# A change to a kernel

A Trainium2 kernel in raw Bass. Each change is traced through the code before it is run; then its result is given, and at the end why.

## The inputs

From the reference program:

~~~python
D_MODEL = 2048
BATCH = 1
SEQ = 256
DEPTH = 2
CHUNK = 64
N_MEM = 256
HEAD_DIM = 64
A_HEADS = 16
A_LEFT_CHUNKS = 8
A_BAND = (A_LEFT_CHUNKS + 1) * CHUNK
REL_CLIP = 128
B_HEADS = 16
B_KV_HEADS = 2
B_GROUP = B_HEADS // B_KV_HEADS
B_WINDOW = 128
B_LEFT_CHUNKS = B_WINDOW // CHUNK - 1
ROPE_THETA = 10000.0
A_W = A_HEADS * HEAD_DIM
B_QW = B_HEADS * HEAD_DIM
B_KW = B_KV_HEADS * HEAD_DIM
ATT_IN = 3 * A_W + B_QW + 2 * B_KW
ATT_OUT = A_W + B_QW
D_RNN = D_MODEL
RNN_BLOCKS = 16
RNN_BLOCK_W = D_RNN // RNN_BLOCKS
RNN_CONV = 4
LRU_C = 8.0
XA_HEADS = 4
XA_HEAD_DIM = 128
XA_W = XA_HEADS * XA_HEAD_DIM
D_FF = 5632
FFN_CONV = 3
EPS = 1e-6
N_ATT = (DEPTH + 1) // 2
N_REC = DEPTH // 2
kernel_name = "hybrid_chunked_relpos_swa_sink_rglru_convffn"
~~~

The reference program's inputs, by name, type and shape:

~~~text
x: float32 [1, 256, 2048]
mem: float32 [1, 256, 2048]
att_norm: float32 [1, 2048]
att_w_in: float32 [1, 2048, 4352]
att_a_qnorm: float32 [1, 64]
att_a_knorm: float32 [1, 64]
att_a_relbias: float32 [1, 16, 257]
att_b_qnorm: float32 [1, 64]
att_b_knorm: float32 [1, 64]
att_b_sinks: float32 [1, 16]
att_w_out: float32 [1, 2048, 2048]
rec_norm: float32 [1, 2048]
rec_w_in: float32 [1, 2048, 4096]
rec_conv_w: float32 [1, 4, 2048]
rec_conv_b: float32 [1, 2048]
rec_gate_a_w: float32 [1, 16, 128, 128]
rec_gate_a_b: float32 [1, 2048]
rec_gate_x_w: float32 [1, 16, 128, 128]
rec_gate_x_b: float32 [1, 2048]
rec_lambda: float32 [1, 2048]
rec_w_out: float32 [1, 2048, 2048]
mem_norm: float32 [2048]
xa_norm: float32 [2, 2048]
xa_wq: float32 [2, 2048, 512]
xa_wkv: float32 [2, 2048, 1024]
xa_qnorm: float32 [2, 128]
xa_knorm: float32 [2, 128]
xa_wo: float32 [2, 512, 2048]
ffn_norm: float32 [2, 2048]
ffn_w_up: float32 [2, 2048, 11264]
ffn_conv_w: float32 [2, 3, 11264]
ffn_conv_b: float32 [2, 11264]
ffn_w_down: float32 [2, 5632, 2048]
~~~

## The kernel

This version passes the check below. Parts that the changes do not touch are left out, as marked.

~~~python
import concourse.bass as bass
from concourse import mybir
from contextlib import ExitStack
import numpy as np
P = 128
D_MODEL, SEQ, N_MEM = 2048, 256, 256
KT = D_MODEL // P
TT = SEQ // P
CHUNK, HEAD_DIM = 64, 64
A_HEADS, B_HEADS, B_KV_HEADS, REL_CLIP = 16, 16, 2, 128
XA_HEADS, XA_DIM = 4, 128
XA_W = XA_HEADS * XA_DIM
A_W = A_HEADS * HEAD_DIM
D_FF = 5632
FT = D_FF // P
# ... lines 16 to 18 left out
SLOTS = 4
UE = 1024
COLS = 512
NEG = -1e30
U_FULL = KT // 2
U_BLOCK = KT // 4
U_XA_OUT = XA_HEADS // 4
U_DOWN = FT // 4
N_BLOCKS = D_MODEL // (2 * P)
N_TOK = 8 * U_FULL + U_FULL // 2
N_MEMP = 4 * U_FULL
N_OUT = N_BLOCKS * U_BLOCK
# ... lines 31 to 38 stand in the diff
        self.sem, self.n, self.i, self.per, self.at = sem, 0, None, 0, 0
    def mark(self, ins):
        ins.then_inc(self.sem, 1)
        self.n += 1
        return self.n
    def need(self, eng, n):
        eng.wait_ge(self.sem, n if self.i is None else n + self.i * self.per)
    def link(self, eng, ins):
        self.need(eng, self.mark(ins))
    def enter(self, i, per):
        self.i, self.per, self.at = i, per, self.n
# ... lines 50 to 52 left out
def trunk(nc, t):
    F, R = mybir.dt.float32, mybir.dt.float32r
    ALU, ACT, X = mybir.AluOpType, mybir.ActivationFunctionType, mybir.AxisListType.X
    ctx = ExitStack()
    with ctx:
# ... lines 58 to 69 left out
        def sem(name):
            return ctx.enter_context(nc.semaphore(name))
        xT = sb("xT", [KT, SEQ])
        XG = top[0]
        xg_hl = sb("xg_hl", [KT, 2, SEQ], R)
        xg_hi, xg_lo = xg_hl[:, :, 0, :], xg_hl[:, :, 1, :]
# ... lines 76 to 78 left out
        AR = top[0]
        a_hl = sb("a_hl", [FT, 2, SEQ], R)
# ... lines 81 to 83 left out
        FFN = top[0]
        u_buf = sb("u_buf", [4, SEQ + 2])
        y_buf = sb("y_buf", [4, SEQ])
        kmem = [at("kmem0", FFN, [XA_HEADS, N_MEM]), sb("kmem1", [XA_HEADS, N_MEM])]
# ... lines 88 to 90 left out
        rb = at("rb", top[0], [TT, P])
        sq = sb("sq", [SEQ])
        r_bc = sb("r_bc", [SEQ])
        ident = sb("ident", [P])
        ones = sb("ones", [P])
        gains = sb("gains", [7, KT])
# ... lines 97 to 100 left out
        hgain = sb("hgain", [6])
# ... lines 102 to 135 left out
        xq = at("xq", R1, [XA_HEADS, SEQ])
        xq_sq = at("xq_sq", R1 + 4096, [XA_HEADS, SEQ])
# ... lines 138 to 140 left out
        x_sq = {name: y_buf if name == "down0" else at(f"x_sq_{name}", R2 + 20480, [4, SEQ])
# ... lines 142 to 152 left out
        cross = at("cross", AR + size([FT - 1, 2, SEQ]), [2, SEQ])
        ps = ctx.enter_context(nc.psum_tensor("ps", [P, 8, COLS], F))
        raw_full = [sem(f"raw_full{s}") for s in range(SLOTS)]
        hi_done, lo_done, pe_unit = sem("hi_done"), sem("lo_done"), sem("pe_unit")
        gains_in, table_in, mem_in, bias_in = sem("gains_in"), sem("table_in"), sem("mem_in"), sem("bias_in")
        x_in = [sem(f"x_in{i}") for i in range(len(X_PARTS) - 1)]
        gate_w_in, fconv_in = sem("gate_w_in"), sem("fconv_in")
        ones_ready, rope_ready, bias_ok = sem("ones_ready"), sem("rope_ready"), sem("bias_ok")
        mem_hi, mem_lo, xg_h, xg_l = sem("mem_hi"), sem("mem_lo"), sem("xg_h"), sem("xg_l")
        xsq_ready, xsq_used, acc_ready, ssq_ps = sem("xsq_ready"), sem("xsq_used"), sem("acc_ready"), sem("ssq_ps")
        var_ready, rtok_ready = sem("var_ready"), sem("rtok_ready")
        rb_ready, rbc_ps, rbc_ready = sem("rb_ready"), sem("rbc_ps"), sem("rbc_ready")
        tok_free, mem_free, ysq_ready, yvar_ready = sem("tok_free"), sem("mem_free"), sem("ysq_ready"), sem("yvar_ready")
        yrq_ready, yn_ready, yT_ps, yT_done = sem("yrq_ready"), sem("yn_ready"), sem("yT_ps"), sem("yT_done")
        s_even, s_ps, s_used, nmax_ready = sem("s_even"), sem("s_ps"), sem("s_used"), sem("nmax_ready")
        exp_done, prob_ready, bv2_ready = sem("exp_done"), sem("prob_ready"), sem("bv2_ready")
# ... lines 169 to 175 stand in the diff
        g_ready, g_hi, g_lo = sem("g_ready"), sem("g_hi"), sem("g_lo")
        pad_ready, rtap_done, tap_ready, xr_ready = sem("pad_ready"), sem("rtap_done"), sem("tap_ready"), sem("xr_ready")
        cross_ready, u_scaled, c_scaled, g_scaled = sem("cross_ready"), sem("u_scaled"), sem("c_scaled"), sem("g_scaled")
        gates_ps, r_ready, i_ready, t_ready = sem("gates_ps"), sem("r_ready"), sem("i_ready"), sem("t_ready")
        a_ready, sqrt_ready, ix_ready, m_ready = sem("a_ready"), sem("sqrt_ready"), sem("ix_ready"), sem("m_ready")
        u_ready, h_ready, gp_ready = sem("u_ready"), sem("h_ready"), sem("gp_ready")
        ry_ready, ry_hi, ry_lo = sem("ry_ready"), sem("ry_hi"), sem("ry_lo")
        sp_exp, sp_done = sem("sp_exp"), sem("sp_done")
        out_done = sem("out_done")
        chains = {n: Chain(sem(f"{n}_self")) for n in ("act", "dve", "pool")}
        first = {}
# ... lines 187 to 193 left out
        fblock = {}
# ... lines 195 to 199 left out
        cblock = {"up0": 0, "rec": FT, "up1": FT + 16}
        ATT, MEM, XA0, FFN0, REC, XA1, FFN1 = range(7)
        GAIN = {MEM: 0, ATT: 1, REC: 2, XA0: 3, XA1: 4, FFN0: 5, FFN1: 6}
        XG_BEFORE = {ATT: 0, XA0: KT, FFN0: 2 * KT, REC: 3 * KT, XA1: 4 * KT, FFN1: 5 * KT}
# ... lines 204 to 224 left out
        def split_hi(act, c, i=None, per=0):
            s = c % SLOTS
            act.wait_ge(raw_full[s], times(16 * (c // SLOTS + 1), i, 16 * (per // SLOTS)))
            if c >= SLOTS:
                act.wait_ge(pe_unit, times(c - SLOTS + 1, i, per))
            nc.scalar.activation(w_hi[:, s, :], raw[:, s, :], ACT.Copy).then_inc(hi_done, 1)
        def split_lo(dve, c, i=None, per=0):
            s = c % SLOTS
            dve.wait_ge(hi_done, times(c + 1, i, per))
            nc.vector.tensor_tensor(w_lo[:, s, :], raw[:, s, :], w_hi[:, s, :].bitcast(F),
                                    ALU.subtract).then_inc(lo_done, 1)
        def feature_unit(pe, c, k0, nk, hi, lo, bank, start, stop, middle=None):
# ... lines 237 to 246 left out
        def pair_part(pe, c, k0, ks, x, bank, start, stop, i=None, per=0, ready=None, done=True):
# ... lines 248 to 262 left out
            if done:
                last.then_inc(pe_unit, 1)
        def pair_unit(pe, c, k0, x, bank, start, stop, i=None, per=0, ready=None):
            pair_part(pe, c, k0, range(4), x, bank, start, stop, i, per, ready)
        def sum_part(pe, c, ks, x, bank, ready, done=True):
            s = c % SLOTS
            pe.wait_ge(lo_done, c + 1)
            for k in ks:
                ready(k)
                for m in range(2):
                    w = slice((2 * k + m) * P, (2 * k + m + 1) * P)
                    for q, (a, b) in enumerate(((w_hi, 0), (w_hi, 1), (w_lo, 0))):
                        last = nc.tensor.matmul(ps[:, bank + m, 0:SEQ], a[:, s, w], x[:, k, b, :],
                                                start=k == 0 and q == 0, stop=k == XA_HEADS - 1 and q == 2)
            if done:
                last.then_inc(pe_unit, 1)
        def token_unit(pe, c, k0, nk, hi, lo, bank, start, stop):
            s, n = c % SLOTS, UE // nk
            pe.wait_ge(lo_done, c + 1)
            for k in range(nk):
                for tt in range(TT):
                    tok, w = slice(tt * P, tt * P + P), slice(k * n, k * n + n)
                    for q, (a, b) in enumerate(((hi, w_hi), (hi, w_lo), (lo, w_hi))):
                        last = nc.tensor.matmul(ps[:, bank + tt, 0:n], a[:, k0 + k, tok], b[:, s, w],
# ... lines 287 to 293 stand in the diff
                last = nc.tensor.matmul(stat_cols(n)[:, tt:tt + 1], acc[:, tt * P:(tt + 1) * P], ones[:, 0:1],
                                        start=True, stop=True)
            last.then_inc(ssq_ps, 1)
        def stats_dve(dve, n):
            dve.wait_ge(ssq_ps, n + 1)
            if n >= 1:
                dve.wait_ge(rtok_ready, n)
            nc.vector.tensor_scalar(v_tok[:, :], stat_cols(n), 1.0 / D_MODEL, EPS, ALU.mult, ALU.add).then_inc(var_ready, 1)
        BC = [FFN0, REC, FFN1]
# ... lines 303 to 305 left out
        def rows_dve(dve, n):
            j = BC.index(n)
            dve.wait_ge(rtok_ready, n + 1)
            if j:
                dve.wait_ge(rbc_ps, j)
            for tt in range(TT):
                last = nc.vector.tensor_scalar(rb[:, tt, :], ones[:, :], r_tok[:, n, tt:tt + 1], None, ALU.mult)
            last.then_inc(rb_ready, 1)
# ... lines 314 to 324 stand in the diff
                x = src[:, tile, :]
                ch.link(pool, nc.gpsimd.tensor_tensor(sq[:, :], x, x, ALU.mult))
                last = nc.gpsimd.tensor_tensor(acc[:, :], acc[:, :], sq[:, :], ALU.add)
                ch.link(pool, last)
        TABLES = [(ident[:, :], "ident"), (hgain[:, :], "hgain"), (rope_t[:, :, :, :], "rope_t"), (rope_g, "rope_g"),
# ... lines 330 to 332 left out
        def _(sp):
# ... lines 334 to 336 left out
            sp.dma_start(gains[:, :, :], t["gains"]).then_inc(gains_in, 16)
            for s, (k0, k1) in enumerate(zip(X_PARTS, X_PARTS[1:])):
                sp.dma_start(xT[:, k0:k1, :], t["x_t"][:, k0:k1, :]).then_inc(x_in[s], 16)
# ... lines 340 to 347 left out
            for b in range(N_BLOCKS):
                sp.wait_ge(proj_free, fblock["down1"] + b + 3)
                sp.dma_start(t["out_t"][:, 2 * b:2 * b + 2, :], xT[:, 2 * b:2 * b + 2, :]).then_inc(out_done, 16)
            sp.wait_ge(out_done, 16 * N_BLOCKS)
        def flat(ap):
            return ap.rearrange("p a n -> p (a n)")
# ... lines 354 to 361 left out
        def column(buf, index, i=None, per=0):
# ... lines 363 to 366 left out
        SQ_BEFORE = {"out0": 0, "xo0": N_BLOCKS, "down0": 2 * N_BLOCKS, "out1": 3 * N_BLOCKS, "xo1": 4 * N_BLOCKS}
        AFTER = {"out0": XA0, "xo0": FFN0, "down0": REC, "out1": XA1, "xo1": FFN1, "down1": None}
        UNITS = {"out0": U_BLOCK, "out1": U_BLOCK, "xo0": U_XA_OUT, "xo1": U_XA_OUT, "down0": U_DOWN, "down1": U_DOWN}
# ... lines 370 to 379 left out
        def _(pe):
# ... lines 381 to 421 left out
            def scores(g):
# ... lines 423 to 429 left out
                for j, tile in ((0, 0), (2, 0), (0, 1), (2, 1), (1, 1), (3, 1), (1, 0), (3, 0)):
                    part = slice((j % 2) * 64, (j % 2) * 64 + 64)
# ... lines 432 to 494 left out
            def out_section(name, ready, scale, base):
                units, c0 = UNITS[name], first[name]
                def tile_there(k):
                    if k % scale == 0:
                        pe.wait_ge(ready, base + k // scale + 1)
                def blocks(i, qs):
                    for q in qs:
                        pe.wait_ge(proj_free, times(fblock[name] + q + 1, i, 4))
                        for u in range(units):
                            pair_unit(pe, c0 + q * units + u, 4 * u, a_hl, 2 * (q % 2), u == 0, u == units - 1,
# ... lines 505 to 514 stand in the diff
                        blocks(i, range(4))
            def cross_attention(l):
                n, c0 = XA_NORM[l], first[f"xq{l}"]
                def head_scores(h):
# ... lines 519 to 527 stand in the diff
                    for kt in range(2):
                        for tt in range(TT):
                            last = nc.tensor.transpose(ps[:, h, kt * SEQ + tt * P:kt * SEQ + (tt + 1) * P],
                                                       xp[:, h, tt, kt * P:(kt + 1) * P], ident[:, :])
                    last.then_inc(xpT_ps, 1)
                def head_values(h):
                    pe.wait_ge(xpT_done, 4 * l + h + 1)
                    for kt in range(2):
                        last = nc.tensor.matmul(ps[:, 4 + h, 0:SEQ], vmem[l][:, kt, h * XA_DIM:(h + 1) * XA_DIM], xpT[:, h, kt, :],
                                                start=kt == 0, stop=kt == 1)
                    last.then_inc(xo_ps, 1)
# ... lines 539 to 545 stand in the diff
                        pe.wait_ge(proj_free, fblock[f"xo{l}"] + 2)
                    pe.wait_ge(xg_l, XG_BEFORE[n] + 8 * half + 8)
                    feature_unit(pe, c0 + u, 8 * half, 8, xg_hi, xg_lo, h, half == 0, half == 1,
                                 (lambda: head_scores(2)) if u == 7 else None)
                    if u == 2:
                        stats_pe(pe, n)
                    if u == 3:
                        head_scores(0)
                    if u == 5:
                        head_scores(1)
                    if u == 6:
                        head_transposes(0)
                head_values(0)
# ... lines 559 to 592 stand in the diff
            def rec_section():
                c0, f0 = first["rec"], fblock["rec"]
                def block_units(half, c, i, hook=None, ready=None):
                    for u in range(2 * U_BLOCK):
                        q, k = 2 * half + u // U_BLOCK, 4 * (u % U_BLOCK)
                        if k == 0:
                            pe.wait_ge(proj_free, times(f0 + q + 1, i, 4))
                        pair_unit(pe, c + u, k, xg_hl, 2 * (q % 2), k == 0, k == KT - 4, i, 4 * U_BLOCK,
                                  ready if q == 0 else None)
# ... lines 602 to 611 left out
                def tile_there(k):
                    pe.wait_ge(xg_l, XG_BEFORE[REC] + k + 1)
# ... lines 614 to 635 left out
        def _(act):
            ch = chains["act"]
            A = nc.scalar.activation
# ... lines 639 to 756 left out
            act.wait_ge(pe_unit, first["mem"] + N_MEMP)
            for b in range(8):
# ... lines 759 to 761 left out
                A(pair_tiles(a_hi, 2 * b, 2), oT[:, 2 * b:2 * b + 2, :], ACT.Copy).then_inc(oT_hi, 1)
            def out_section(name):
                units, c0, n = UNITS[name], first[name], AFTER[name]
                def body(i, c0, b0):
                    for pos in range(4 * units):
                        c, q = c0 + pos, block_done(name, b0, pos)
                        if name == "out1" and b0 == 0:
                            for u in LAST_STEPS.get(pos, ()):
                                rec_step(3, u)
                        if c + SLOTS < N_UNITS:
                            split_hi(act, c + SLOTS, i, 4 * units)
                        if n is not None and q is not None:
                            act.wait_ge(xsq_used, times(SQ_BEFORE[name] + b0 + q, i, 4))
                            act.wait_ge(proj_free, times(fblock[name] + b0 + q + 3, i, 4))
                            for m in range(2):
                                k = 2 * (b0 + q) + m
                                dst = xg_hi[:, k, :] if i is None else flat(xg_hi[:, bass.ds(i * 8 + k, 1), :])
                                src = xT[:, k, :] if i is None else flat(xT[:, bass.ds(i * 8 + k, 1), :])
                                A(dst, src, ACT.Copy, scale=column(gains_flat, GAIN[n] * KT + k, i, 8)).then_inc(xg_h, 1)
                            part = 2 * (q % 2)
                            A(flat(x_sq[name][:, part:part + 2, :]), tiles_at(xT, 2 * (b0 + q), 2, i, 8), ACT.Square).then_inc(xsq_ready, 1)
                if name in ("out1", "down1"):
                    body(None, c0, 0)
                    body(None, c0 + 4 * units, 4)
                else:
                    with act.Fori(0, 2) as i:
                        body(i, c0, 0)
            def cross_attention(l):
# ... lines 790 to 797 stand in the diff
                        last = A(xp[:, h, tt, :], ps[:, 4 + h, tt * N_MEM:(tt + 1) * N_MEM], ACT.Exp, scale=xs[:, 3, h, tt:tt + 1],
                                 bias=xs[:, 4, h, tt:tt + 1], accum_out=xs[:, 5, h, tt:tt + 1])
                    last.then_inc(xe_done, 1)
                def transposed(h):
                    act.wait_ge(xpT_ps, 4 * l + h + 1)
                    A(flat(xpT[:, h, :, :]), ps[:, h, :], ACT.Copy).then_inc(xpT_done, 1)
                def outputs(h):
                    act.wait_ge(xo_ps, 4 * l + h + 1)
                    A(a_hi[:, h, :], ps[:, 4 + h, 0:SEQ], ACT.Copy).then_inc(xo_hi, 1)
# ... lines 807 to 821 left out
                exps(3)
                transposed(2)
                transposed(3)
                outputs(2)
# ... lines 826 to 832 stand in the diff
                    if i is not None or half or b0:
                        act.wait_ge(g_ready, times(b0 + half, i, 2))
                    act.wait_ge(u_scaled, times(2 * (b0 + half) + 1, i, 4))
                    taps(i, half, (2, 3))
                    act.wait_ge(conv_done, times(b0 + half + 1, i, 2))
                    A(flat(y_buf[:, 2:4, :]), flat(y_buf[:, 2:4, :]), ACT.Gelu_apprx_tanh).then_inc(gelu_done, 1)
                def value_taps(i, half):
                    if i is not None or half or b0:
                        act.wait_ge(g_lo, times(b0 + half, i, 2))
                    act.wait_ge(u_scaled, times(2 * (b0 + half) + 2, i, 4))
                    taps(i, half, (0, 1))
                    act.wait_ge(g_ready, times(b0 + half + 1, i, 2))
                    A(pair_tiles(a_hi, 2 * half, 2, i, 4), y_buf[:, 0:2, :], ACT.Copy).then_inc(g_hi, 1)
                def taps(i, half, tiles):
                    for m in tiles:
                        w = 4 * (4 * half + m)
# ... lines 849 to 870 stand in the diff
                            value_taps(i, half)
                body(None)
                with act.Fori(1, FT // 4) as i:
                    body(i)
            def cross_part(c, block, bank, i):
                act.wait_ge(pe_unit, times(c + 1, i, 4 * U_BLOCK))
                act.wait_ge(proj_free, times(block + 2, i, 4))
                A(cross[:, :, :], ps[:, bank:bank + 2, SEQ:2 * SEQ], ACT.Copy).then_inc(cross_ready, 1)
            def rec_step(i, u):
# ... lines 880 to 900 left out
                if u == GATES_AT + 2:
                    act.wait_ge(r_ready, times(4, i, 4))
                    for m in range(4):
                        A(sqrt_t[:, m, :], r_gate[:, m, :], ACT.Tanh, scale=column(c2, m, i, 4)).then_inc(t_ready, 1)
# ... lines 905 to 944 left out
        def _(dve):
            ch = chains["dve"]
            V = nc.vector
            def low(dst, src, gain, hi, count):
                V.scalar_tensor_tensor(dst, src, gain, hi.bitcast(F), ALU.mult, ALU.subtract).then_inc(count, 1)
# ... lines 950 to 972 left out
            for c in range(N_TOK):
# ... lines 974 to 987 left out
                for nb, b in enumerate(NORMED):
# ... lines 989 to 994 left out
                    if c == EVAC[b] + 2:
                        dve.wait_ge(yrq_ready, nb + 1)
                        ins = V.tensor_tensor(y4, y4, by_head(nb, nh, hd), ALU.mult)
# ... lines 998 to 1083 left out
            def outputs(g):
                dve.wait_ge(o_ps, g + 1)
                for e in range(2):
                    part = slice(64 * e, 64 * e + 64)
# ... lines 1088 to 1099 left out
            for g in range(8):
# ... lines 1101 to 1112 left out
                if g == 7:
                    dve.wait_ge(pT_act, 8)
                    dve.wait_ge(yT_done, len(NORMED) + 2)
                    for _ in range(2):
                        V.engine_nop().then_inc(proj_free, 1)
# ... lines 1118 to 1124 left out
                if g == 0:
                    dve.wait_ge(tok_free, TOK.index("bkv") + 1)
                    for e in range(2):
                        last = V.tensor_copy(bv2[:, :, :, e, :], bv[:, :, :].rearrange("p t (h d) -> p t h d", h=2))
                    last.then_inc(bv2_ready, 1)
            for b in range(2, 8):
                low_outputs(b)
            def out_section(name):
# ... lines 1133 to 1139 stand in the diff
                            for u in LAST_STEPS.get(pos, ()):
                                rec_work(3, u)
# ... lines 1142 to 1154 stand in the diff
                            dve.wait_ge(proj_free, times(fblock[name] + b0 + q + 3, i, 4))
                            for m in range(2):
                                k = 2 * (b0 + q) + m
                                dve.wait_ge(xg_h, times(XG_BEFORE[n] + k + 1, i, 8))
                                if i is None:
                                    dst, src, hi = xg_lo[:, k, :], xT[:, k, :], xg_hi[:, k, :]
                                else:
                                    dst, src, hi = (flat(z[:, bass.ds(i * 8 + k, 1), :]) for z in (xg_lo, xT, xg_hi))
                                low(dst, src, column(gains_flat, GAIN[n] * KT + k, i, 8), hi, xg_l)
                    if i is not None:
                        ch.leave(2)
                if name in ("out1", "down1"):
                    body(None, c0, 0)
                    body(None, c0 + 4 * units, 4)
                else:
                    with dve.Fori(0, 2) as i:
                        body(i, c0, 0)
            def cross_attention(l):
                n, c0 = XA_NORM[l], first[f"xq{l}"]
                r2, rs = xs[:, 7, 0, :], xs[:, 7, 1, :]
                def largest(h):
                    mx, var = xs[:, 0, h, :], xs[:, 1, h, :]
                    dve.wait_ge(xs_ps, 4 * l + h + 1)
                    ch.link(dve, V.tensor_tensor(var, ps[:, h, SEQ:SEQ + TT], r2, ALU.mult))
                    V.tensor_scalar(var, var, EPS, None, ALU.add).then_inc(xvar_ready, 1)
                    V.tensor_reduce(mx, ps[:, 4 + h, :].rearrange("p (t n) -> p t n", t=TT), op=ALU.max, axis=X)
                def factors(h):
                    mx, rqh, f, nb = (xs[:, k, h, :] for k in (0, 2, 3, 4))
                    dve.wait_ge(xrq_ready, 4 * l + h + 1)
# ... lines 1184 to 1215 left out
                factors(3)
                outputs(1)
                normalise(3)
                outputs(2)
# ... lines 1220 to 1226 stand in the diff
                    dve.wait_ge(proj_free, times(f0 + q + 3, i, 4))
                    part = u_buf[:, tile:tile + 2, 2:2 + SEQ]
                    V.tensor_tensor(part, part, r_bc[:, :].unsqueeze(1).to_broadcast([P, 2, SEQ]), ALU.mult).then_inc(u_scaled, 1)
                def conv(i, half, tiles, x0):
                    middle = []
                    for x, m in enumerate(tiles):
                        dve.wait_ge(tap_done, times(4 * (b0 + half) + x0 + x + 1, i, 8))
                        middle.append(ch.mark(V.scalar_tensor_tensor(y_buf[:, m, :], u_buf[:, m, 1:1 + SEQ],
                                                                     column(fconv, 4 * (4 * half + m) + 1, i, 32),
                                                                     y_buf[:, m, :], ALU.mult, ALU.add)))
                    for x, m in enumerate(tiles):
                        ch.need(dve, middle[x])
                        ins = V.scalar_tensor_tensor(y_buf[:, m, :], u_buf[:, m, 0:SEQ], column(fconv, 4 * (4 * half + m), i, 32),
# ... lines 1240 to 1246 left out
                def gate_part(i, q, half):
                    scale(i, q, 2)
                    conv(i, half, (2, 3), 0)
                def value_part(i, q, half):
                    scale(i, q, 0)
                    conv(i, half, (0, 1), 2)
                    dve.wait_ge(gelu_done, times(b0 + half + 1, i, 2))
                    V.tensor_tensor(flat(y_buf[:, 0:2, :]), flat(y_buf[:, 0:2, :]), flat(y_buf[:, 2:4, :]), ALU.mult).then_inc(g_ready, 1)
                    dve.wait_ge(g_hi, times(b0 + half + 1, i, 2))
                    V.tensor_tensor(pair_tiles(a_lo, 2 * half, 2, i, 4), y_buf[:, 0:2, :],
                                    pair_tiles(a_hi, 2 * half, 2, i, 4).bitcast(F), ALU.subtract).then_inc(g_lo, 1)
# ... lines 1258 to 1284 stand in the diff
                        else:
                            value_part(i, q, half)
                    if i is not None:
                        ch.leave(FT // 4 - 1)
# ... lines 1289 to 1291 left out
            def rec_block(i, q):
                dve.wait_ge(cross_ready, times(cblock["rec"] + q + 1, i, 4))
                if q in (2, 3) and i is not None:
                    dve.wait_ge(ry_ready, i)
                part = 2 * (q % 2)
                dst = g_rec[:, part:part + 2, :] if q in (2, 3) else c_buf[:, part:part + 2, 3:3 + SEQ]
                V.tensor_tensor(dst, cross[:, :, :], ps[:, part:part + 2, 0:SEQ], ALU.add).then_inc(proj_free, 1)
                if q in (1, 3):
                    dve.wait_ge(proj_free, times(fblock["rec"] + q + 3, i, 4))
# ... lines 1301 to 1303 left out
            def rec_taps(i, j):
                for m in range(4):
# ... lines 1306 to 1309 left out
                    V.scalar_tensor_tensor(xr[:, m, :], c_buf[:, m, j:j + SEQ], column(rconst_flat, 8 * m + j, i, 32),
                                           xr[:, m, :], ALU.mult, ALU.add).then_inc(tap_ready if j else xr_ready, 1)
# ... lines 1312 to 1375 left out
        def _(pool):
# ... lines 1377 to 1422 left out
            def out_section(name):
                n = AFTER[name]
                pool.wait_ge(ssq_ps, n)
                ch.link(pool, G.memset(acc[:, :], 0.0))
                with pool.Fori(0, N_BLOCKS // 2) as i:
                    ch.enter(i, 2)
                    for q in range(2):
                        pool.wait_ge(xsq_ready, times(SQ_BEFORE[name] + q + 1, i, 2))
                        pool.wait_ge(xsq_used, times(SQ_BEFORE[name] + q + 1, i, 2))
                        ch.link(pool, G.tensor_tensor(acc[:, :], acc[:, :], x_sq[name][:, 2 * q, :], ALU.add))
                        G.tensor_tensor(acc[:, :], acc[:, :], x_sq[name][:, 2 * q + 1, :], ALU.add).then_inc(xsq_used, 1)
                    ch.leave(N_BLOCKS // 2)
                pool.wait_ge(xsq_used, SQ_BEFORE[name] + N_BLOCKS + 1)
                G.engine_nop().then_inc(acc_ready, 1)
                if n not in XA_NORM:
                    stats_pool(pool, n)
# ... lines 1439 to 1453 left out
            pool.dma_start(fconv[:, :], t["fconv1"]).then_inc(fconv_in, 16)
            out_section("down0")
            pool.wait_ge(pe_unit, first["rec"])
# ... lines 1457 to 1465 left out
def _stream(inp):
    def blocks(w, nk, n):
        k, cols = w.shape
        return w.reshape(k // (nk * P), nk, P, cols // n, n).transpose(3, 0, 2, 1, 4).reshape(-1, P, nk * n)
    def pairs(w, n, swap=False):
        k, cols = w.shape
        w = w.reshape(k, 2, cols // 2 // n, n)
        if swap:
            w = w[:, ::-1]
        return w.transpose(0, 2, 1, 3).reshape(k, cols)
    a = {k: np.asarray(v) for k, v in inp.items()}
    w_in = a["att_w_in"][0]
    parts = [blocks(w_in[:, :2 * A_W], 2, COLS), blocks(w_in[:, 4 * A_W:], 4, 2 * P),
             blocks(w_in[:, 3 * A_W:4 * A_W], 2, COLS), blocks(w_in[:, 2 * A_W:3 * A_W], 2, COLS),
             blocks(a["xa_wkv"][0], 2, COLS), blocks(a["xa_wkv"][1], 2, COLS), blocks(a["att_w_out"][0], 4, 2 * P)]
    for l in range(2):
        if l:
            parts += [blocks(pairs(a["rec_w_in"][0], COLS, swap=True), 4, 2 * P)]
            wo = blocks(a["rec_w_out"][0], 4, 2 * P)
# ... lines 1485 to 1492 stand in the diff
def _by_tile(v):
    v = v.reshape(-1, v.shape[-1] // P, P)
    return v.transpose(2, 1, 0)
def _arrays(inp):
    a = {k: np.asarray(v) for k, v in inp.items()}
    out = {"w_stream": _stream(inp), "x_t": _feature_major(a["x"][0]), "mem_t": _feature_major(a["mem"][0])}
    gains = [a["mem_norm"], a["att_norm"][0], a["rec_norm"][0], a["xa_norm"][0], a["xa_norm"][1], a["ffn_norm"][0], a["ffn_norm"][1]]
    out["gains"] = _by_tile(np.stack(gains)).transpose(0, 2, 1)
    out["ident"] = np.eye(P, dtype=np.float32)
# ... lines 1502 to 1516 left out
    half = HEAD_DIM // 2
# ... lines 1518 to 1523 left out
    swap = lambda g: np.concatenate([g[half:], g[:half]])
# ... lines 1525 to 1544 left out
~~~

## The check

Each version is built for the chip and then run in the instruction-level simulator with its race detector on. The run must end, and the outputs must be finite and agree with the reference within bounds. A version can fail by a data race, a semaphore race, a deadlock, NaN or inf, wrong values, a read of memory that it has not written, or a refusal by the build. The simulator fills memory that was never written with NaN and refuses most reads of bytes that still belong to an earlier tile. The race detector takes semaphore waits and drains, with what follows from them, as order. Queue order serves between TensorE's matmuls and transposes, except in the row-tile case below; on another engine it does not order a compute instruction's write after an earlier compute instruction's read, whatever the distance. It also counts as data races, when nothing orders them, two engines on one PSUM bank and 32-partition quadrant, reads included; two matmuls from different row tiles of one tiling mode into one bank and quadrant; and two Pool instructions in which different Q7 cores both read or both write the same 16 partitions, the cores being counted from each operand's start partition. A wait on an engine's compute instruction covers its earlier compute instructions. Most reads of SBUF or PSUM bytes last written under another tensor's name are refused, padding included.

## Change 1, to the kernel above

~~~diff
--- before.py
+++ after.py
@@ -31,8 +31,11 @@
 N_XQ, N_XO = 2 * XA_HEADS, N_BLOCKS * U_XA_OUT
 N_UP, N_DOWN = FT * U_BLOCK, N_BLOCKS * U_DOWN
 N_REC = 16 * U_BLOCK
-OUT1_ORDER = [(0, 0), (0, 1), (0, 2), (1, 0), (1, 1), (1, 2), (0, 3), (1, 3)]
-XO_BANK = (0, 4, 2, 6)
+OUT1_ORDER = [(0, 0), (0, 1), (0, 2), (1, 0), (1, 1), (1, 2), (2, 0), (2, 1), (2, 2), (0, 3), (1, 3), (2, 3)]
+WOVEN = [("x", 0), ("x", 1), ("x", 2), ("x", 3), ("x", 4), ("u", 0), ("x", 5), ("x", 6), ("u", 4), ("x", 7), ("u", 1), ("u", 5),
+         ("u", 2), ("u", 6), ("u", 3), ("u", 7)]
+XO_BANK = (0, 4, 2, 6, 0, 2, 0, 2)
+UP_BANK = (4, 6, 0, 2)
 XQ_ORDER = [(0, 0), (1, 0), (0, 1), (2, 0), (1, 1), (3, 0), (2, 1), (3, 1)]
 class Chain:
     def __init__(self, sem):
@@ -169,7 +172,7 @@
         pT_ps, pT_act, pT_dve, o_ps, o_done = sem("pT_ps"), sem("pT_act"), sem("pT_dve"), sem("o_ps"), sem("o_done")
         oT_hi, oT_lo = sem("oT_hi"), sem("oT_lo")
         proj_free = sem("proj_free")
-        xq_ready, xs_ps, xvar_ready, xrq_ready = sem("xq_ready"), sem("xs_ps"), sem("xvar_ready"), sem("xrq_ready")
+        xq_ready, xs_ps, xvar_ready, xrq_ready, xqsq_ready = sem("xq_ready"), sem("xs_ps"), sem("xvar_ready"), sem("xrq_ready"), sem("xqsq_ready")
         xf_ready, xe_done, xp_ready, xpT_ps = sem("xf_ready"), sem("xe_done"), sem("xp_ready"), sem("xpT_ps")
         xpT_done, xo_ps, xo_hi, xo_lo = sem("xpT_done"), sem("xo_ps"), sem("xo_hi"), sem("xo_lo")
         tap_done, conv_done, gelu_done = sem("tap_done"), sem("conv_done"), sem("gelu_done")
@@ -287,7 +290,7 @@
                                                 start=start and k == 0 and q == 0, stop=stop and k == nk - 1 and q == 2)
             last.then_inc(pe_unit, 1)
         def stat_cols(n):
-            return ps[:, 7, COLS - TT:COLS]
+            return ps[:, 3 if n in (FFN0, FFN1) else 7, COLS - TT:COLS]
         def stats_pe(pe, n):
             pe.wait_ge(acc_ready, n + 1)
             for tt in range(TT):
@@ -314,11 +317,12 @@
         def bcast_pe(pe, n):
             pe.wait_ge(rb_ready, BC.index(n) + 1)
             for tt in range(TT):
-                last = nc.tensor.matmul(ps[:, 6, tt * P:(tt + 1) * P], rb[:, tt, :], ident[:, :], start=True, stop=True)
+                last = nc.tensor.matmul(ps[:, 2 if n in (FFN0, FFN1) else 6, tt * P:(tt + 1) * P], rb[:, tt, :], ident[:, :],
+                                        start=True, stop=True)
             last.then_inc(rbc_ps, 1)
         def bcast_act(act, n):
             act.wait_ge(rbc_ps, BC.index(n) + 1)
-            nc.scalar.activation(r_bc[:, :], ps[:, 6, 0:SEQ], ACT.Copy).then_inc(rbc_ready, 1)
+            nc.scalar.activation(r_bc[:, :], ps[:, 2 if n in (FFN0, FFN1) else 6, 0:SEQ], ACT.Copy).then_inc(rbc_ready, 1)
         def sum_squares(pool, src, tiles):
             ch = chains["pool"]
             for tile in tiles:
@@ -505,10 +509,10 @@
                                       i, 4 * units, tile_there)
                 if name == "out1":
                     for x, (q, u) in enumerate(OUT1_ORDER):
-                        if u == 0:
+                        if u == 0 and q < 2:
                             pe.wait_ge(proj_free, fblock[name] + q + 1)
                         pair_unit(pe, c0 + x, 4 * u, a_hl, 2 * q, u == 0, u == units - 1, ready=tile_there)
-                    blocks(None, (2, 3))
+                    blocks(None, (3,))
                     blocks(1, range(4))
                 else:
                     with pe.Fori(0, 2) as i:
@@ -519,9 +523,12 @@
                     pe.wait_ge(xq_ready, 4 * l + h + 1)
                     for tt in range(TT):
                         tok = slice(tt * P, (tt + 1) * P)
-                        nc.tensor.matmul(ps[:, h, SEQ + tt:SEQ + tt + 1], xq_sq[:, h, tok], ones[:, 0:1], start=True, stop=True)
-                        last = nc.tensor.matmul(ps[:, 4 + h, tt * N_MEM:(tt + 1) * N_MEM], xq[:, h, tok], kmem[l][:, h, :],
-                                                start=True, stop=True)
+                        nc.tensor.matmul(ps[:, 4 + h, tt * N_MEM:(tt + 1) * N_MEM], xq[:, h, tok], kmem[l][:, h, :],
+                                         start=True, stop=True)
+                    pe.wait_ge(xqsq_ready, 4 * l + h + 1)
+                    for tt in range(TT):
+                        tok = slice(tt * P, (tt + 1) * P)
+                        last = nc.tensor.matmul(ps[:, h, SEQ + tt:SEQ + tt + 1], xq_sq[:, h, tok], ones[:, 0:1], start=True, stop=True)
                     last.then_inc(xs_ps, 1)
                 def head_transposes(h):
                     pe.wait_ge(xp_ready, 4 * l + h + 1)
@@ -539,7 +546,9 @@
                 def head_there(h):
                     pe.wait_ge(xo_lo, 4 * l + h + 1)
                 def out_part(q, heads):
-                    sum_part(pe, first[f"xo{l}"] + q, heads, a_hl, XO_BANK[q % 4], head_there, heads[-1] == XA_HEADS - 1)
+                    sum_part(pe, first[f"xo{l}"] + WOVEN.index(("x", q)), heads, a_hl, XO_BANK[q], head_there, heads[-1] == XA_HEADS - 1)
+                def up_there(k):
+                    pe.wait_ge(xg_l, XG_BEFORE[(FFN0, FFN1)[l]] + k + 1)
                 pe.wait_ge(proj_free, fblock[f"xo{l}"] + 1)
                 for u, (h, half) in enumerate(XQ_ORDER):
                     if h == 2 and half == 0:
@@ -559,34 +568,40 @@
                 head_transposes(1)
                 head_scores(3)
                 head_values(1)
-                out_part(0, (0, 1))
+                out_part(0, (0,))
+                out_part(1, (0,))
+                out_part(0, (1,))
                 head_transposes(2)
-                out_part(1, (0, 1))
+                out_part(1, (1,))
                 head_transposes(3)
                 head_values(2)
                 head_values(3)
                 for h in (2, 3):
                     for q in range(2):
                         out_part(q, (h,))
-                for q in range(2, N_BLOCKS):
-                    if q >= 4:
-                        pe.wait_ge(proj_free, fblock[f"xo{l}"] + q - 1)
-                    out_part(q, range(XA_HEADS))
+                for pos, (kind, j) in enumerate(WOVEN):
+                    if kind == "x" and j >= 2:
+                        if j >= 4:
+                            pe.wait_ge(proj_free, fblock[f"xo{l}"] + 2 + (0, 2, 4, 5)[j - 4] + 1)
+                        out_part(j, range(XA_HEADS))
+                    if kind == "u":
+                        q, u = j // U_BLOCK, j % U_BLOCK
+                        if u == 0:
+                            pe.wait_ge(proj_free, fblock[f"xo{l}"] + 2 + (1, 3)[q] + 1)
+                        pair_unit(pe, first[f"xo{l}"] + pos, 4 * u, xg_hl, UP_BANK[q], u == 0, u == U_BLOCK - 1, ready=up_there)
+                    if pos == 12:
+                        stats_pe(pe, (FFN0, FFN1)[l])
+                bcast_pe(pe, (FFN0, FFN1)[l])
             def up_section(l):
                 n, c0, f0 = (FFN0, FFN1)[l], first[f"up{l}"], fblock[f"up{l}"]
-                def tile_there(k):
-                    pe.wait_ge(xg_l, XG_BEFORE[n] + k + 1)
                 def body(i):
-                    for u in range(4 * U_BLOCK):
+                    for u in range(2 * U_BLOCK if i is None else 0, 4 * U_BLOCK):
                         q, k = u // U_BLOCK, 4 * (u % U_BLOCK)
                         if k == 0:
                             pe.wait_ge(proj_free, times(f0 + q + 1, i, 4))
-                        pair_unit(pe, c0 + u, k, xg_hl, 2 * (q % 2), k == 0, k == KT - 4, i, 4 * U_BLOCK,
-                                  tile_there if i is None and q == 0 else None)
-                        if i is None and u == 3:
-                            stats_pe(pe, n)
-                        if i is None and u == 5:
-                            bcast_pe(pe, n)
+                            if i is None and q == 3:
+                                pe.wait_ge(rbc_ready, BC.index(n) + 1)
+                        pair_unit(pe, c0 + u, k, xg_hl, 2 * (q % 2), k == 0, k == KT - 4, i, 4 * U_BLOCK)
                 body(None)
                 with pe.Fori(1, FT // 4) as i:
                     body(i)
@@ -790,8 +805,8 @@
                 c0 = first[f"xq{l}"]
                 def queries(h, c):
                     act.wait_ge(pe_unit, c + 1)
-                    A(xq[:, h, :], ps[:, h, 0:SEQ], ACT.Copy, scale=hgain[:, 2 + l:3 + l])
-                    A(xq_sq[:, h, :], ps[:, h, 0:SEQ], ACT.Square).then_inc(xq_ready, 1)
+                    A(xq[:, h, :], ps[:, h, 0:SEQ], ACT.Copy, scale=hgain[:, 2 + l:3 + l]).then_inc(xq_ready, 1)
+                    A(xq_sq[:, h, :], ps[:, h, 0:SEQ], ACT.Square).then_inc(xqsq_ready, 1)
                 def exps(h):
                     act.wait_ge(xf_ready, 4 * l + h + 1)
                     for tt in range(TT):
@@ -826,7 +841,23 @@
                 outputs(3)
                 for u in (N_XQ - 2, N_XQ - 1):
                     split_hi(act, c0 + u + SLOTS)
-                out_section(f"xo{l}")
+                woven(l)
+            def woven(l):
+                c0, n, name = first[f"xo{l}"], (FFN0, FFN1)[l], f"xo{l}"
+                for pos, (kind, j) in enumerate(WOVEN):
+                    split_hi(act, c0 + pos + SLOTS)
+                    if kind == "x":
+                        act.wait_ge(xsq_used, SQ_BEFORE[name] + j)
+                        act.wait_ge(proj_free, fblock[name] + j + 3)
+                        for k in (2 * j, 2 * j + 1):
+                            A(xg_hi[:, k, :], xT[:, k, :], ACT.Copy, scale=gains[:, GAIN[n], k:k + 1]).then_inc(xg_h, 1)
+                        part = 2 * (j % 2)
+                        A(flat(x_sq[name][:, part:part + 2, :]), flat(xT[:, 2 * j:2 * j + 2, :]), ACT.Square).then_inc(xsq_ready, 1)
+                    elif j % U_BLOCK == U_BLOCK - 1:
+                        q = j // U_BLOCK
+                        if q == 0 and l:
+                            act.wait_ge(fconv_in, 16)
+                        cross_part(c0 + pos, fblock[f"up{l}"] + q, UP_BANK[q], None)
             def up_section(l):
                 n, c0, f0, b0, x0 = (FFN0, FFN1)[l], first[f"up{l}"], fblock[f"up{l}"], l * FT // 2, cblock[f"up{l}"]
                 def gate_taps(i, half):
@@ -849,22 +880,18 @@
                         A(y_buf[:, m, :], u_buf[:, m, 2:2 + SEQ], ACT.Identity, scale=column(fconv, w + 2, i, 32),
                           bias=column(fconv, w + 3, i, 32)).then_inc(tap_done, 1)
                 def body(i):
-                    for u in range(4 * U_BLOCK):
-                        if i is None and u == 6:
+                    for u in range(2 * U_BLOCK if i is None else 0, 4 * U_BLOCK):
+                        if i is None and u == 8:
                             bcast_act(act, n)
                         split_hi(act, c0 + u + SLOTS, i, 4 * U_BLOCK)
-                        if i is None and u == 6:
+                        if i is None and u == 8:
                             gate_taps(i, 0)
-                        if i is None and u == 8:
+                        if i is None and u == 9:
                             value_taps(i, 0)
                         if u % U_BLOCK < U_BLOCK - 1:
                             continue
                         q, half = u // U_BLOCK, u // U_FULL
-                        if i is None and q == 0 and l:
-                            act.wait_ge(fconv_in, 16)
                         cross_part(c0 + u, f0 + q, 2 * (q % 2), i)
-                        if i is None and q < 2:
-                            continue
                         if q % 2 == 0:
                             gate_taps(i, half)
                         else:
@@ -1133,7 +1160,7 @@
                 units, c0, n = UNITS[name], first[name], AFTER[name]
                 def body(i, c0, b0):
                     if i is not None:
-                        ch.enter(i, 0 if units == 1 else 4)
+                        ch.enter(i, 4)
                     for pos in range(4 * units):
                         c, q = c0 + pos, block_done(name, b0, pos)
                         if name == "out1" and b0 == 0:
@@ -1142,13 +1169,9 @@
                         if q is not None:
                             dve.wait_ge(pe_unit, times(c + 1, i, 4 * units))
                             x = tiles_at(xT, 2 * (b0 + q), 2, i, 8).rearrange("p (a n) -> p a n", a=2)
-                            bank = 2 * (q % 2)
-                            if units == 1:
-                                bank = XO_BANK[q]
-                                V.tensor_tensor(x, x, ps[:, bank:bank + 2, 0:SEQ], ALU.add).then_inc(proj_free, 1)
-                            else:
-                                ch.link(dve, V.tensor_tensor(x, x, ps[:, bank:bank + 2, 0:SEQ], ALU.add))
-                                V.tensor_tensor(x, x, ps[:, bank:bank + 2, SEQ:2 * SEQ], ALU.add).then_inc(proj_free, 1)
+                            bank = 4 if name == "out1" and b0 == 0 and q == 2 else 2 * (q % 2)
+                            ch.link(dve, V.tensor_tensor(x, x, ps[:, bank:bank + 2, 0:SEQ], ALU.add))
+                            V.tensor_tensor(x, x, ps[:, bank:bank + 2, SEQ:2 * SEQ], ALU.add).then_inc(proj_free, 1)
                         if c + SLOTS < N_UNITS:
                             split_lo(dve, c + SLOTS, i, 4 * units)
                         if n is not None and q is not None:
@@ -1220,7 +1243,30 @@
                 outputs(3)
                 for u in (N_XQ - 2, N_XQ - 1):
                     split_lo(dve, c0 + u + SLOTS)
-                out_section(f"xo{l}")
+                woven(l)
+            def woven(l):
+                c0, n, name = first[f"xo{l}"], (FFN0, FFN1)[l], f"xo{l}"
+                ch.link(dve, V.memset(u_buf[:, :, 0:2], 0.0))
+                for pos, (kind, j) in enumerate(WOVEN):
+                    if kind == "x":
+                        dve.wait_ge(pe_unit, c0 + pos + 1)
+                        x = xT[:, 2 * j:2 * j + 2, :]
+                        V.tensor_tensor(x, x, ps[:, XO_BANK[j]:XO_BANK[j] + 2, 0:SEQ], ALU.add).then_inc(proj_free, 1)
+                    elif j % U_BLOCK == U_BLOCK - 1:
+                        q = j // U_BLOCK
+                        dve.wait_ge(cross_ready, cblock[f"up{l}"] + q + 1)
+                        V.tensor_tensor(u_buf[:, 2 - 2 * q:4 - 2 * q, 2:2 + SEQ], cross[:, :, :], ps[:, UP_BANK[q]:UP_BANK[q] + 2, 0:SEQ],
+                                        ALU.add).then_inc(proj_free, 1)
+                    if pos == 13:
+                        stats_dve(dve, n)
+                    if pos == 14:
+                        rows_dve(dve, n)
+                    split_lo(dve, c0 + pos + SLOTS)
+                    if kind == "x":
+                        dve.wait_ge(proj_free, fblock[name] + j + 3)
+                        for k in (2 * j, 2 * j + 1):
+                            dve.wait_ge(xg_h, XG_BEFORE[n] + k + 1)
+                            low(xg_lo[:, k, :], xT[:, k, :], gains[:, GAIN[n], k:k + 1], xg_hi[:, k, :], xg_l)
             def up_section(l):
                 n, c0, f0, b0, x0 = (FFN0, FFN1)[l], first[f"up{l}"], fblock[f"up{l}"], l * FT // 2, cblock[f"up{l}"]
                 def scale(i, q, tile):
@@ -1258,27 +1304,21 @@
                 def body(i):
                     if i is not None:
                         ch.enter(i - 1, UP_DVE)
-                    for u in range(4 * U_BLOCK):
+                    for u in range(2 * U_BLOCK if i is None else 0, 4 * U_BLOCK):
                         c, q, half = c0 + u, u // U_BLOCK, u // U_FULL
                         last = u % U_BLOCK == U_BLOCK - 1
                         if last:
-                            if i is None and q == 0:
-                                ch.link(dve, V.memset(u_buf[:, :, 0:2], 0.0))
                             dve.wait_ge(cross_ready, times(x0 + q + 1, i, 4))
                             bank, tile = 2 * (q % 2), 2 - 2 * (q % 2)
                             V.tensor_tensor(u_buf[:, tile:tile + 2, 2:2 + SEQ], cross[:, :, :], ps[:, bank:bank + 2, 0:SEQ],
                                             ALU.add).then_inc(proj_free, 1)
-                        if i is None and u == 3:
-                            stats_dve(dve, n)
-                        if i is None and u == 5:
-                            rows_dve(dve, n)
                         split_lo(dve, c + SLOTS, i, 4 * U_BLOCK)
-                        if i is None and u == 6:
+                        if i is None and u == 8:
                             dve.wait_ge(rbc_ready, BC.index(n) + 1)
-                            gate_part(i, 0, half)
-                        if i is None and u == 8:
+                            gate_part(i, 0, 0)
+                        if i is None and u == 9:
                             value_part(i, 1, 0)
-                        if not last or (i is None and q < 2):
+                        if not last:
                             continue
                         if q % 2 == 0:
                             gate_part(i, q, half)
@@ -1485,8 +1525,9 @@
             parts += [wo[[U_BLOCK * q + u for q, u in OUT1_ORDER]], wo[len(OUT1_ORDER):]]
         xq = blocks(a["xa_wq"][l], 8, P)
         xq = xq[[2 * h + half for h, half in XQ_ORDER]]
-        parts += [xq, blocks(a["xa_wo"][l], 4, 2 * P),
-                  blocks(pairs(a["ffn_w_up"][l], 2 * P, swap=True), 4, 2 * P), blocks(a["ffn_w_down"][l], 4, 2 * P)]
+        xo, up = blocks(a["xa_wo"][l], 4, 2 * P), blocks(pairs(a["ffn_w_up"][l], 2 * P, swap=True), 4, 2 * P)
+        woven = np.stack([(xo if kind == "x" else up)[j] for kind, j in WOVEN])
+        parts += [xq, woven, up[len(WOVEN) - N_XO:], blocks(a["ffn_w_down"][l], 4, 2 * P)]
     return np.ascontiguousarray(np.concatenate(parts, 0))
 def _feature_major(x):
     return np.ascontiguousarray(x.T.reshape(-1, P, x.shape[0]).transpose(1, 0, 2))
~~~

### Trace

1. Hunks in order.
 - Constants: OUT1_ORDER grows to 12 units; WOVEN has 16 entries; XO_BANK becomes (0,4,2,6,0,2,0,2); UP_BANK is (4,6,0,2).
 - One new semaphore, `xqsq_ready`.
 - `stat_cols` uses bank 3 and `bcast` uses bank 2 for FFN0/FFN1.
 - PE `out_section`: out1 block 2 goes to bank 4 without a proj_free wait.
 - PE `head_scores`: scores come first, then sums of squares behind `xqsq_ready`.
 - PE `out_part`: unit index comes from WOVEN. Early parts are reordered to q0h0, q1h0, q0h1, transposes(2), q1h1. A woven loop follows.
 - PE/ACT/DVE `up_section`: the first body starts at u=8.
 - ACT `queries` increments after each write; ACT and DVE gain `woven`.
 - DVE `out_section`: bank 4 for out1 block 2, and the single-unit path goes.
 - `_stream`: units are interleaved to match.

2. Do the stream and unit numbers agree? N_XO = 8·1 = 8, and WOVEN holds x0..x7 and u0..u7, 16 units. The stream takes `woven`, then `up[16-8:]`, that is `up[8:]`. If first["up"] is first["xo"]+8, body(None) at u=8 uses first["xo"]+16, the unit after the woven ones. Loop bodies still take 16 units each from there. This agrees.

3. Are proj_free values right in the woven loop? Write f for fblock["xo"]. The evacuation of block j brings the count to f+j+3. DVE evacuates x0..x7 at positions 0,1,2,3,4,6,7,9, then up block 0 at 14 and block 1 at 15.
 - PE x4 (bank 0) waits f+3: x0 is out.
 - x5 (bank 2) waits f+5: x2 is out.
 - x6 (bank 0) waits f+7: x4 is out.
 - x7 (bank 2) waits f+8: x5 is out.
 - up 0 (bank 4) waits f+4: x1 is out.
 - up 1 (bank 6) waits f+6: x3 is out.
 Every reuse is covered by the previous owner of the same bank pair.

4. Can the up units deadlock on xg? u0 and u4 need tiles 0..3, from x0 and x1 at positions 0 and 1. u1 and u5 (10, 11) need x2, x3. u2 and u6 (12, 13) need x4, x5. u3 and u7 (14, 15) need x6, x7. All the producers sit at earlier positions. `stats_pe` at 12 needs the squares of x7, issued by ACT at 9, and Pool consumes these without waiting on later PE work. No cycle appears here.

5. Do bank 3 statistics and bank 2 broadcasts meet a reader? x7 is in banks 2 and 3. The statistics wait for acc_ready, behind the square of x7, behind `act.wait_ge(proj_free, fblock[name] + j + 3)`, so x7 has left the banks. Broadcast to bank 2 waits for rb_ready, which follows the DVE statistics read. Up block 3 (banks 2 and 3) waits for `rbc_ready`. Block 2 uses banks 0 and 1, whose x6 is out by then. This closes.

6. Does `head_scores` read xq_sq too early? ACT increments xq_ready on xq and xqsq_ready on xq_sq. PE waits for xqsq_ready before the sum matmuls into bank h, so ACT's Square has also finished reading bank h. Closed by `pe.wait_ge(xqsq_ready, 4 * l + h + 1)`.

7. The reordered early parts. The PE order is now:
 `head_values(1)`, `out_part(0, (0,))`, `out_part(1, (0,))`, `out_part(0, (1,))`.
 `head_values(1)` writes `ps[:, 4 + h, 0:SEQ]`, which is bank 5, columns 0..255. Its readers are ACT `outputs(1)`, `A(a_hi[:, h, :], ps[:, 4 + h, 0:SEQ], ACT.Copy)`, and DVE `outputs(1)`. The DVE body is left out, but the low part is what a_hi dropped, so it needs the full PSUM value.
 `out_part(1, (0,))` has XO_BANK[1] = 4 and writes `ps[:, bank + m, 0:SEQ]` for m = 0, 1: banks 4 and 5, columns 0..255. With k=0 and q=0, start is true, so it overwrites. Is head 1 out of bank 5 by then?

8. List every wait PE makes between `head_values(1)` and that write.
 - `out_part(0, (0,))`: lo_done for unit xo+0, and `xo_lo >= 4l+1` (head 0).
 - `out_part(1, (0,))`: lo_done for unit xo+1, and again `xo_lo >= 4l+1`.
 Head 1 would give xo_lo = 4l+2; that is first awaited in `out_part(0, (1,))`, after the write. Before the change `out_part(0, (0, 1))` waited for head 1 before any part of q=1, which protected bank 5.

9. Could lo_done supply the order indirectly? Unit xo+1 is xq+9. DVE's printed tail is `factors(3)`, `outputs(1)`, `normalise(3)`, `outputs(2)`, `outputs(3)`, then `split_lo` for xq+10 and xq+11 (xo+2, xo+3). lo_done counts units in order and no split stands between `outputs(1)` and that tail, so the split for xo+1 precedes `outputs(1)` on DVE. Reaching lo_done = first["xo"]+2 therefore says nothing about DVE's read of bank 5. The xo_lo value 4l+1 belongs to head 0's output. ACT's `outputs(1)` is among left-out lines, but the DVE reader alone stays unordered.
 For bank 4 the write is fine, since xo_lo 4l+1 follows head 0's evacuation. Banks 0 and 1 for q0 are also fine: `head_values(1)` waited for xpT_done 4l+2, so both transposes have been copied out.

10. The effect: TensorE writes bank 5 while DVE may be reading it or may not have read it yet, on all quadrants. The Trainium skill's PSUM page says that two engines on one bank and quadrant at once raise a collision, and that the chip does not arbitrate. The bytes are also identical, so head 1's output may be lost. This occurs at l=0 already.

11. Remaining places.
 - out1 block 2 enters banks 4 and 5 without a proj_free wait; the earlier users in the recurrent section and `block_done` are left out, so that stays open, and it runs later.
 - Block 3 waits fblock+4, which is block 1's evacuation, right for bank 2.
 - u_buf shares bytes with kmem0; the DVE memset follows `outputs(3)`, which depends on head 3's scores through the softmax chain, so kmem0's last read is behind it.

12. Weighing. Numbering, woven bank reuse and the statistics banks hold. The first fault met is in layer 0's cross attention: `out_part(1, (0,))` writes bank 5 after waiting only for head 0, while head 1's values still have an unordered DVE reader. The missing edge exists on every schedule, so the race detector should report it before any wrong value is compared. The forecast is a data race on PSUM bank 5.

Verdict before the run: it fails with a data race (chance of passing: 4 in 100).

### Result

The version failed with a data race.

~~~text
PsumBankConflict: PSUM bank conflict (core 0): Activation READ(ps) and the earlier PE WRITE(ps) both use PSUM bank 5, partitions 0-31, and nothing orders them: the earlier instruction is PE instruction #2290 and engine Activation is only synchronized with PE instructions through #2278.
Prior Instruction I-2581 :  PE Matmult out=[dt.float32@ps_set+2560:[[4096, 128], [1, 256]]] in=[dt.float32r@a_hl_54_set:[[22528, 128], [1, 256]], dt.float32r@w_lo_53_set+1152:[[4096, 128], [1, 128]]] start_tensor_calc=False stop_tensor_calc=False tile_size=(128, 128) tile_position=(0, 0) 
Current Instruction I-8702 : ACT Activation wait:S[xo_ps]>=2 out=[dt.float32r@a_hl_54_set+512:[[22528, 128], [1, 256]]] in=[dt.float32@ps_set+2560:[[4096, 128], [1, 256]], 0, 1, 0] func=ActivationFunctionType.Copy  update:S[xo_hi]++1
~~~

## Trying a fix

Steps 7 to 10 found it. `ps_set+2560` is bank 5; #2290 is the sixth matmul of `out_part(1, (0,))`, while ACT's `xo_ps>=2` read is `outputs(1)`, covered only through #2278. The repair must put head 1's `xo_lo` wait before that write.

~~~diff
--- before.py
+++ after.py
@@ -570,6 +570,6 @@
                 head_values(1)
                 out_part(0, (0,))
+                out_part(0, (1,))
                 out_part(1, (0,))
-                out_part(0, (1,))
                 head_transposes(2)
                 out_part(1, (1,))
~~~

`out_part(0, (1,))` waits for `xo_lo` 4l+2, which likely follows both reads of bank 5, and itself writes only banks 0 and 1. The unpatched kernel waited for head 1 at this point too, so no new deadlock is expected, and `pe_unit` still counts block 0 before block 1. The main risk is a second fault hidden so far: out1 block 2 enters bank 4 with no `proj_free` wait, and its earlier users are left out. Chance of passing: 77 in 100.

The patched version passed the check.

The pass confirms that starting block 1 after `out_part(0, (1,))` orders the reuse of bank 5, and it covers the out1 entry into bank 4 only as one whole run; no chip was used. The patch cures the fault and gives up block 1's start before head 1 is ready. "The unpatched kernel waited" fits only the kernel before the change; the failing version wrote bank 5 first. That `xo_lo` follows both reads was a guess at left-out lines.

## Why change 1 failed

The deciding rule, that two engines on one PSUM bank and quadrant must be ordered, is in the check's text and on the Trainium skill's PSUM page. Before the change, `out_part(0, (0, 1))` made TensorE wait for head 1 before block 1 began. A run on a chip could go wrong, depending on timing: a collision raises an error and mostly gives the reader wrong data, and a late read finds head 1 overwritten.

The trace in hindsight. Steps 7 and 8 decided it, and they hold. The trace followed the DVE reader, while the message names the ACT one in `outputs(1)`; both belong to head 1 in bank 5. The DVE read rested on left-out lines and an inference that it needs the PSUM value, though the body of ACT's `outputs` was printed, its call for head 1 being left out. Step 9's count holds: xo+1 is xq+9, and the tail splits are xq+10 and xq+11. Step 11 left the out1 block 2 entry into banks 4 and 5 open; the patched version keeps that code and passes, which settles it for the simulator.

To carry over. When a matmul's write into PSUM moves earlier, check for every bank it spans that the waits before it, with what follows from them, cover every other engine's earlier use of that bank in the quadrants written, not just the operand being consumed.
